# A change to a kernel

A Trainium2 kernel in Tile. Each change is traced through the code before it is run; then its result is given, and at the end why.

## The inputs

From the reference program:

~~~python
D_MODEL = 2048
BATCH = 1
SEQ = 256
DEPTH = 2
HEAD_DIM = 128
MIX_WIDTH = D_MODEL
A_HEADS = 4
A_NOPE = 128
A_ROPE = 64
A_V = 128
Q_LORA_RANK = 448
KV_LORA_RANK = 512
B_HEADS = 6
B_KV_HEADS = 2
B_GROUP = B_HEADS // B_KV_HEADS
GRID_W = 64
C_HEADS = 6
C_BRANCHES = ((128, 1), (512, 4), (2048, 16))
D_FF = 4 * D_MODEL
ROPE_THETA = 10000.0
Q_BLOCK = 128
EPS = 1e-6
NEG_INF = -1e30
IN_SIZES = (Q_LORA_RANK, KV_LORA_RANK, A_ROPE,
            B_HEADS * HEAD_DIM, B_KV_HEADS * HEAD_DIM, B_KV_HEADS * HEAD_DIM,
            C_HEADS * HEAD_DIM, C_HEADS * HEAD_DIM, C_HEADS * HEAD_DIM)
IN_WIDTH = sum(IN_SIZES)
OUT_SIZES = (A_HEADS * A_V, B_HEADS * HEAD_DIM, C_HEADS * HEAD_DIM)
kernel_name = "hymba_style_mla_gqa2d_dilated_encoder"
_drawn_inputs = setup_inputs
def setup_inputs(seed: int = 0) -> dict:
    key = jax.random.key(seed)
    ks = jax.random.split(key, 16)
    f32 = jnp.float32
    def nrm(k, shape, scale):
        return jax.random.normal(k, shape, f32) * scale
    def gain(k, shape):
        return 1.0 + 0.02 * jax.random.normal(k, shape, f32)
    return {
        "x": jax.random.normal(ks[0], (BATCH, SEQ, D_MODEL), f32),
        "ln1_g": gain(ks[1], (DEPTH, D_MODEL)),
        "w_in": nrm(ks[2], (DEPTH, D_MODEL, IN_WIDTH), D_MODEL ** -0.5),
        "g_q_a": gain(ks[3], (DEPTH, Q_LORA_RANK)),
        "w_uq": nrm(ks[4], (DEPTH, Q_LORA_RANK, A_HEADS * (A_NOPE + A_ROPE)), Q_LORA_RANK ** -0.5),
        "g_kv_a": gain(ks[5], (DEPTH, KV_LORA_RANK)),
        "w_ukv": nrm(ks[6], (DEPTH, KV_LORA_RANK, A_HEADS * (A_NOPE + A_V)), KV_LORA_RANK ** -0.5),
        "g_qn_b": gain(ks[7], (DEPTH, HEAD_DIM)),
        "g_kn_b": gain(ks[8], (DEPTH, HEAD_DIM)),
        "g_out": gain(ks[9], (DEPTH, MIX_WIDTH)),
        "w_out": nrm(ks[10], (DEPTH, MIX_WIDTH, D_MODEL), MIX_WIDTH ** -0.5),
        "ln2_g": gain(ks[11], (DEPTH, D_MODEL)),
        "w_ff1": nrm(ks[12], (DEPTH, D_MODEL, D_FF), D_MODEL ** -0.5),
        "w_ff2": nrm(ks[13], (DEPTH, D_FF, D_MODEL), D_FF ** -0.5),
        "ln_f_g": gain(ks[14], (D_MODEL,)),
    }
def setup_inputs(seed=0):
    import zlib
    import numpy as np
    out = dict(_drawn_inputs(seed))
    spreads = {}
    factors = {'g_q_a': 8.0,
     'g_kv_a': 4.593,
     'g_qn_b': 6.376,
     'g_kn_b': 6.73,
     'g_out': 2.99,
     'ln2_g': 3.117,
     'ln_f_g': 2.822}
    for name, (base, spread) in spreads.items():
        noise = np.random.default_rng([zlib.crc32(name.encode()), seed]).standard_normal(out[name].shape)
        drawn = base * np.exp(spread * noise) if base else spread * noise
        out[name] = __import__('jax').numpy.asarray(drawn.astype(out[name].dtype))
    for name, factor in factors.items():
        out[name] = (out[name] * factor).astype(out[name].dtype)
    return out
~~~

## The kernel

This version passes the check below.

~~~python
import math
from collections import defaultdict
from contextlib import ExitStack
import concourse.bass as bass
import concourse.tile as tile
from concourse import mybir
from concourse.masks import make_identity
from concourse._compat import with_exitstack
F32 = mybir.dt.float32
F32R = mybir.dt.float32r
AF = mybir.ActivationFunctionType
ALU = mybir.AluOpType
AX = mybir.AxisListType
PSUM = bass.MemoryType.PSUM
P = 128
T = 256
D = 2048
KT = 16
DEPTH = 2
EPS = 1e-6
NG = 58
HL_BUFS = 5
RAW_BUFS = 5
WARM = 12
def split_chunks(n):
    return [n] if n <= 1024 else [n // 2, n // 2]
GROUP = {"s": 0, "a": 0, "b": 0, "u": 1, "v": 0, "c": 0, "o": 2, "p": 2, "w": 2, "f": 3, "g": 4}
NGROUP = 5
def layer_units():
    names = [f"s{c}" for c in range(4)] + [f"a{m}" for m in range(4, 8)]
    names += ["b0", "b1", "un", "b2", "b3", "ur", "b4", "b5", "uk", "b6", "b7", "uv"]
    names += [f"v{k}" for k in range(8)]
    names += [f"c{m}" for m in range(12)]
    names += [f"o{m}" for m in range(8)]
    names += [f"p{m}" for m in range(8, 16)]
    names += [f"w{j}" for j in range(4)]
    for q in range(4):
        names += [f"f{16 * q + m}" for m in range(16)]
        names += [f"g{16 * q + m}" for m in range(16)]
    cols = {"ur": 1024, "o": 1280, "w": 1536}
    return [(n, cols.get(n, cols.get(n[0], 2048))) for n in names]
UNITS = layer_units()
POS = {n: i for i, (n, _) in enumerate(UNITS)}
X2_ORDER = list(range(8, 16)) + list(range(8))
@with_exitstack
def kernel_body(
    ctx: ExitStack,
    tc: tile.TileContext,
    xin: bass.AP,
    ws: list,
    gains: bass.AP,
    tabs: bass.AP,
    out: bass.AP,
):
    nc = tc.nc
    pe, act, dve, pool, sp = nc.tensor, nc.scalar, nc.vector, nc.gpsimd, nc.sync
    ctx.enter_context(tc.manual_schedule())
    const = ctx.enter_context(tc.tile_pool(name="const", bufs=1))
    sb = ctx.enter_context(tc.tile_pool(name="sb", bufs=1))
    ps = ctx.enter_context(tc.tile_pool(name="ps", bufs=1, space=PSUM))
    uid = [0]
    def nm(s):
        uid[0] += 1
        return f"{s}_{uid[0]}"
    def ring(dt=F32):
        return sb.tile([P, 512], dt, tag="ring", name=nm("ring"), bufs=29)
    def hxt():
        return sb.tile([P, 512], F32R, tag="hx", name=nm("hx"), bufs=16)
    def t1k():
        return sb.tile([P, T], F32, tag="t", name=nm("t"), bufs=6)
    def z2():
        return sb.tile([P, 512], F32, tag="z2", name=nm("z2"), bufs=3)
    def stat(n):
        return sb.tile([P, n], F32, tag=f"st{n}", name=nm("st"), bufs=8)
    def accbank():
        return ps.tile([P, 512], F32, tag="acc", name=nm("acc"), bufs=4)
    def attbank():
        return ps.tile([P, 512], F32, tag="att", name=nm("att"), bufs=3)
    units = [(l,) + u for l in range(DEPTH) for u in UNITS]
    chunks = []
    unit_chunks = []
    off = defaultdict(int)
    for (l, name, n) in units:
        ids = []
        g = l * NGROUP + GROUP[name[0]]
        for c in split_chunks(n):
            ids.append(len(chunks))
            chunks.append((g, off[g], c))
            off[g] += P * c
        unit_chunks.append(ids)
    raw_t, hi_t, lo_t = {}, {}, {}
    loaded = [0]
    splitted = [0]
    def load_to(c):
        while loaded[0] < min(c, len(chunks)):
            k = loaded[0]
            g, o, n = chunks[k]
            t = sb.tile([P, 1024], F32, tag="raw", name=nm("raw"), bufs=RAW_BUFS)
            sp.dma_start(out=t[:, :n], in_=ws[g][o:o + P * n].rearrange("(p n) -> p n", n=n))
            raw_t[k] = t
            loaded[0] += 1
    def split_to(c):
        while splitted[0] < min(c, len(chunks)):
            k = splitted[0]
            load_to(k + 1)
            n = chunks[k][2]
            t = raw_t.pop(k)
            hi = sb.tile([P, 1024], F32R, tag="hi", name=nm("hi"), bufs=HL_BUFS)
            lo = sb.tile([P, 1024], F32R, tag="lo", name=nm("lo"), bufs=HL_BUFS)
            act.activation(out=hi[:, :n], in_=t[:, :n], func=AF.Copy)
            dve.tensor_tensor(out=lo[:, :n], in0=t[:, :n], in1=hi[:, :n].bitcast(F32), op=ALU.subtract)
            hi_t[k], lo_t[k] = hi, lo
            splitted[0] += 1
            load_to(splitted[0] + RAW_BUFS)
    ones = const.tile([P, P], F32, name="ones")
    pool.memset(ones, 1.0)
    small = ps.tile([P, 512], F32, name="small")
    for _ in range(WARM):
        pe.matmul(small[:, :P], ones, ones, start=True, stop=True)
    g_sb = const.tile([P, 2 * NG + 16], F32, name="g_sb")
    act.dma_start(out=g_sb, in_=gains)
    xt = [const.tile([P, 2 * T], F32, name=f"xt{g}") for g in range(8)]
    for g in range(8):
        sp.dma_start(out=xt[g], in_=xin[g])
        load_to(min(g + 1, RAW_BUFS))
    ident = const.tile([P, P], F32, name="ident")
    make_identity(nc, ident)
    nhalf = const.tile([P, 16], F32, name="nhalf")
    pool.memset(nhalf, -0.5)
    def xs(m):
        return xt[m // 2][:, (m % 2) * T:(m % 2 + 1) * T]
    def gcol(l, base, k):
        c = l * NG + base + k
        return g_sb[:, c:c + 1]
    G_LN1, G_LN2, G_OUT, G_QA, G_KVA, G_QN, G_KN = 0, 16, 32, 48, 52, 56, 57
    def scaled_split(dst, src, g):
        act.activation(out=dst[:, :T], in_=src, func=AF.Copy, scale=g)
        dve.scalar_tensor_tensor(out=dst[:, T:], in0=src, scalar=g, in1=dst[:, :T].bitcast(F32),
                                 op0=ALU.mult, op1=ALU.subtract)
    def new_acc():
        return sb.tile([P, T], F32, tag="sacc", name=nm("sacc"), bufs=3)
    def add_sq(acc, src, first, n=P):
        if first:
            pool.tensor_tensor(out=acc[:n], in0=src, in1=src, op=ALU.mult)
            return
        s = sb.tile([P, 512], F32, tag="sq", name=nm("sq"), bufs=2)
        pool.tensor_tensor(out=s[:n, :T], in0=src, in1=src, op=ALU.mult)
        pool.tensor_tensor(out=acc[:n], in0=acc[:n], in1=s[:n, :T], op=ALU.add)
    nsum = [0]
    def sums_tile():
        nsum[0] += 1
        c = 16 * (nsum[0] % 8)
        return small[:, c:c + 16]
    def token_sums(b, col, src):
        for tb in range(2):
            pe.matmul(b[:, col + tb:col + tb + 1], src[:, tb * P:(tb + 1) * P], ones[:, 0:1],
                      start=True, stop=True)
    def rsqrt_mean(sums, n, w):
        ms = stat(w)
        r = stat(w)
        dve.tensor_scalar(out=ms, in0=sums, scalar1=1.0 / n, scalar2=EPS, op0=ALU.mult, op1=ALU.add)
        pool.tensor_tensor(out=r, in0=ms, in1=nhalf[:, :w], op=ALU.pow)
        return r
    def bcast_diag(r):
        d = t1k()
        for i in range(2):
            dve.tensor_scalar(out=d[:, i * P:(i + 1) * P], in0=ident, scalar1=r[:, i:i + 1], scalar2=None,
                              op0=ALU.mult)
        return d
    def bcast_mm(d):
        b = small[:, T:]
        for i in range(2):
            pe.matmul(b[:, i * P:(i + 1) * P], ones, d[:, i * P:(i + 1) * P], start=True, stop=True)
        return b
    def bcast_copy(b):
        t = rb_tile()
        act.activation(out=t, in_=b, func=AF.Copy)
        return t
    def rb_tile():
        return sb.tile([P, T], F32, tag="rb", name=nm("rb"), bufs=3)
    def zevac(acc, dst):
        t = t1k()
        act.activation(out=t, in_=acc[:, T:], func=AF.Copy)
        dve.tensor_tensor(out=dst, in0=acc[:, :T], in1=t, op=ALU.add)
    def resid3(acc, m):
        t = t1k()
        act.activation(out=t, in_=acc[:, T:], func=AF.Copy)
        dve.tensor_tensor(out=xs(m), in0=acc[:, :T], in1=xs(m), op=ALU.add)
        pool.tensor_tensor(out=xs(m), in0=xs(m), in1=t, op=ALU.add)
    def resid(acc, m):
        dve.tensor_tensor(out=xs(m), in0=acc[:, :T], in1=xs(m), op=ALU.add)
        dve.tensor_tensor(out=xs(m), in0=acc[:, T:], in1=xs(m), op=ALU.add)
    sched = defaultdict(list)
    nslots = len(units)
    per_layer = nslots // DEPTH
    slot_pe = {}
    slot_ev = {}
    def wtile(i, t, w=P):
        ids = unit_chunks[i]
        per = chunks[ids[0]][2] // w
        c = ids[t // per]
        o = (t % per) * w
        return hi_t[c][:, o:o + w], lo_t[c][:, o:o + w]
    def mm_tile(i, t0, srcs, acc):
        n = len(srcs)
        for k in range(n):
            h, lo = wtile(i, t0 + k)
            s = srcs[k]
            pe.matmul(acc, h, s, start=k == 0, stop=False)
            pe.matmul(acc[:, T:], lo, s[:, :T], start=False, stop=k == n - 1)
    def layer(l):
        base = l * per_layer
        st = layer_state[l]
        def at(name, pos, f, d=0):
            i = POS[name] if isinstance(name, str) else name
            sched[base + i + d, pos].append(f)
        def define(name, f, e):
            slot_pe[base + POS[name]], slot_ev[base + POS[name]] = f, e
        hx = st["hx"]
        def load_tables():
            st["ta"] = ring()
            act.dma_start(out=st["ta"], in_=tabs[0])
            st["tb"] = ring()
            act.dma_start(out=st["tb"], in_=tabs[1])
        def gain_tables():
            for k, gi in (("tbq", G_QN), ("tbk", G_KN)):
                t = ring()
                dve.tensor_scalar(out=t, in0=st["tb"], scalar1=gcol(l, gi, 0), scalar2=None, op0=ALU.mult)
                st[k] = t
        def rope32(z, tab):
            zc = z.rearrange("p (a t) -> p a t", t=T)
            t1 = z2()
            t2 = z2()
            c = tab[:, 0:T].unsqueeze(1).to_broadcast([P, 2, T])
            s_ = tab[:, T:2 * T].unsqueeze(1).to_broadcast([P, 2, T])
            v1 = t1.rearrange("p (a t) -> p a t", t=T)
            v2 = t2.rearrange("p (a t) -> p a t", t=T)
            for eng, d, s in ((dve, 96, 64), (pool, 0, 32), (pool, 32, 0), (pool, 64, 96)):
                eng.tensor_tensor(out=v2[d:d + 32], in0=zc[s:s + 32], in1=s_[s:s + 32], op=ALU.mult)
            pool.tensor_tensor(out=v1, in0=zc, in1=c, op=ALU.mult)
            return t1, t2
        def rope_add(t1, t2):
            d = ring()
            dve.tensor_tensor(out=d, in0=t1, in1=t2, op=ALU.add)
            return d
        def gemm_acc(name, t0, srcs, acc=None):
            if acc is None:
                acc = accbank()
            mm_tile(base + POS[name], t0, srcs, acc)
            return acc
        at("s1", "post", load_tables)
        at("s3", "post", gain_tables)
        def a_ev(m, acc):
            if m == 0:
                st["cq"], st["ckv"] = [], []
                st["accq"], st["acckv"] = new_acc(), new_acc()
            z = t1k()
            zevac(acc, z)
            d = ring(F32R)
            if m < 4:
                scaled_split(d, z, gcol(l, G_QA, m))
                st["cq"].append(d)
                if m < 3:
                    add_sq(st["accq"], z, m == 0)
                else:
                    add_sq(st["accq"], z[0:64], False, 64)
                    st["kr"] = sb.tile([P, T], F32, tag="kr", name=nm("kr"), bufs=1)
                    dve.tensor_copy(out=st["kr"][64:128], in_=z[64:128])
            else:
                scaled_split(d, z, gcol(l, G_KVA, m - 4))
                st["ckv"].append(d)
                add_sq(st["acckv"], z, m == 4)
        def mk_s(c):
            def f():
                if c == 0:
                    st["accs"] = [accbank() for _ in range(4)]
                for k in range(4):
                    s = hx[4 * c + k]
                    for m in range(4):
                        h, lo = wtile(base + POS[f"s{c}"], 4 * k + m)
                        a = st["accs"][m]
                        pe.matmul(a, h, s, start=c + k == 0, stop=False)
                        pe.matmul(a[:, T:], lo, s[:, :T], start=False, stop=c + k == 6)
            def e():
                if c == 3:
                    for m in range(4):
                        a_ev(m, st["accs"][m])
            define(f"s{c}", f, e)
        def mk_a(m):
            def f():
                st["acc"] = gemm_acc(f"a{m}", 0, hx, attbank() if m < 6 else None)
            define(f"a{m}", f, lambda: a_ev(m, st["acc"]))
        for m in range(4):
            mk_s(m)
            mk_a(4 + m)
        def sums(key, *srcs):
            def f():
                b = st["sum_" + key] = sums_tile()
                for i, s in enumerate(srcs):
                    token_sums(b, 2 * i, s())
            return f
        def diag(key):
            def f():
                st["diag"] = bcast_diag(st[key])
            return f
        def bmm():
            st["bc"] = bcast_mm(st["diag"])
        def bcp(key):
            def f():
                st[key] = bcast_copy(st["bc"])
            return f
        def r1_fin():
            r1 = st["r1"] = rsqrt_mean(st["sum_x"][:, 0:2], D, 2)
            st["r1sq"], st["r1h"] = stat(2), stat(2)
            dve.tensor_tensor(out=st["r1sq"], in0=r1, in1=r1, op=ALU.mult)
            dve.tensor_scalar(out=st["r1h"], in0=r1, scalar1=1.0 / math.sqrt(128), scalar2=None, op0=ALU.mult)
        at("a6", "ext", sums("x", lambda: st["accx"]))
        at("a7", "pre", r1_fin)
        at("a7", "post", diag("r1"))
        at("a7", "ext", bmm)
        at("b0", "pre", bcp("r1b"))
        def kpe():
            z, ta = st["kr"], st["ta"]
            k = ring()
            t1, t2 = t1k(), t1k()
            pool.tensor_tensor(out=t1[64:128], in0=z[64:128], in1=ta[64:128, 0:T], op=ALU.mult)
            dve.tensor_tensor(out=t2[64:96], in0=z[96:128], in1=ta[96:128, T:], op=ALU.mult)
            dve.tensor_tensor(out=t2[96:128], in0=z[64:96], in1=ta[64:96, T:], op=ALU.mult)
            dve.tensor_tensor(out=t1[64:128], in0=t1[64:128], in1=t2[64:128], op=ALU.add)
            dve.tensor_tensor(out=k[64:128, :T], in0=t1[64:128], in1=st["r1b"][64:128], op=ALU.mult)
            act.activation(out=k[0:64, :T], in_=k[64:128, :T], func=AF.Copy)
            st["kpe"] = k
        at("b0", "post", kpe)
        def rq_fin():
            b = st["sum_q"]
            t, r = stat(4), stat(4)
            dve.scalar_tensor_tensor(out=t[:, 0:2], in0=b[:, 0:2], scalar=1.0 / 448, in1=st["r1sq"],
                                     op0=ALU.mult, op1=ALU.mult)
            dve.scalar_tensor_tensor(out=t[:, 2:4], in0=b[:, 2:4], scalar=1.0 / 512, in1=st["r1sq"],
                                     op0=ALU.mult, op1=ALU.mult)
            dve.tensor_scalar(out=t, in0=t, scalar1=EPS, scalar2=None, op0=ALU.add)
            pool.tensor_tensor(out=r, in0=t, in1=nhalf[:, :4], op=ALU.pow)
            st["rq_r"] = r
        def rq_fin2():
            r = st["rq_r"]
            st["rqh"], st["rkv"] = stat(2), stat(2)
            dve.scalar_tensor_tensor(out=st["rqh"], in0=r[:, 0:2], scalar=1.0 / math.sqrt(192), in1=st["r1"],
                                     op0=ALU.mult, op1=ALU.mult)
            dve.tensor_tensor(out=st["rkv"], in0=r[:, 2:4], in1=st["r1"], op=ALU.mult)
        at("b0", "ext", sums("q", lambda: st["accq"], lambda: st["acckv"]))
        at("b1", "pre", rq_fin)
        at("b1", "post", rq_fin2)
        at("b1", "post", diag("rkv"))
        at("b1", "ext", bmm)
        at("un", "pre", bcp("rkvb"))
        def mk_b(m):
            def f():
                st["acc"] = gemm_acc(f"b{m}", 0, hx)
            def e():
                if m == 0:
                    st["bq"] = []
                    st["ssb"] = stat(16)
                if m % 2 == 0:
                    st["zb"] = z2()
                zevac(st["acc"], st["zb"][:, (m % 2) * T:(m % 2 + 1) * T])
            define(f"b{m}", f, e)
        for m in range(8):
            mk_b(m)
        def b_sq():
            s = st["sqb"] = sb.tile([P, 512], F32, tag="sq", name=nm("sq"), bufs=2)
            pool.tensor_tensor(out=s, in0=st["zb"], in1=st["zb"], op=ALU.mult)
        def b_rope(p):
            st["br", p] = rope32(st["zb"], st["tbq"] if p < 3 else st["tbk"])
        def b_rope2(p):
            st["bq"].append(rope_add(*st["br", p]))
        def b_sum_copy(p):
            dve.tensor_copy(out=st["ssb"][:, 4 * p:4 * p + 4], in_=st["sum_b"][:, 0:4])
        for p, name in enumerate(("un", "ur", "uk", "uv")):
            at(name, "pre", b_sq)
            at(name, "mid", lambda p=p: b_rope(p))
            at(name, "mid", lambda p=p: b_rope2(p), 1)
            at(name, "ext", sums("b", lambda: st["sqb"], lambda: st["sqb"][:, T:]))
            at(name, "pre", lambda p=p: b_sum_copy(p), 1)
        def rb_fin():
            ssv = st["ssb"].rearrange("p (h t) -> p h t", t=2)
            t, r = stat(16), stat(16)
            tv = t.rearrange("p (h t) -> p h t", t=2)
            r1sq = st["r1sq"].unsqueeze(1).to_broadcast([P, 8, 2])
            dve.scalar_tensor_tensor(out=tv, in0=ssv, scalar=1.0 / 128, in1=r1sq, op0=ALU.mult, op1=ALU.mult)
            dve.tensor_scalar(out=t, in0=t, scalar1=EPS, scalar2=None, op0=ALU.add)
            pool.tensor_tensor(out=r, in0=t, in1=nhalf[:, :16], op=ALU.pow)
            st["rb_r"] = r
        def rb_fin2():
            rv = st["rb_r"].rearrange("p (h t) -> p h t", t=2)
            r1 = st["r1"].unsqueeze(1)
            rs = st["rbh"] = stat(16)
            rsv = rs.rearrange("p (h t) -> p h t", t=2)
            dve.scalar_tensor_tensor(out=rsv[:, 0:6], in0=rv[:, 0:6], scalar=1.0 / math.sqrt(128),
                                     in1=r1.to_broadcast([P, 6, 2]), op0=ALU.mult, op1=ALU.mult)
            dve.tensor_tensor(out=rsv[:, 6:8], in0=rv[:, 6:8], in1=r1.to_broadcast([P, 2, 2]), op=ALU.mult)
            st["rk0"], st["rk1"] = rs[:, 12:14], rs[:, 14:16]
        def kb_scale(j):
            def f():
                b = bcast_copy(st["bc"])
                k = st["bq"][3][:, j * T:(j + 1) * T]
                pool.tensor_tensor(out=k, in0=k, in1=b, op=ALU.mult)
            return f
        at("v0", "pre", rb_fin)
        at("v0", "post", rb_fin2)
        for j in range(2):
            at(f"v{j}", "post", diag(f"rk{j}"))
            at(f"v{j}", "ext", bmm)
            at(f"v{j + 1}", "pre", kb_scale(j))
        def un_pe():
            st["accs"] = [gemm_acc("un", 4 * h, st["cq"]) for h in range(4)]
        def un_ev(j):
            d = ring()
            for k in range(2):
                zevac(st["accs"][2 * j + k], d[:, k * T:(k + 1) * T])
            st.setdefault("qn", []).append(d)
        def ur_pe():
            st["accs"] = [gemm_acc("ur", 4 * j, st["cq"]) for j in range(2)]
        def ur_ev():
            st["zr"] = z2()
            for k in range(2):
                zevac(st["accs"][k], st["zr"][:, k * T:(k + 1) * T])
        def ur_rope():
            st["qrr"] = rope32(st["zr"], st["ta"])
        def ur_rope2():
            st["qr"] = rope_add(*st["qrr"])
        def uk_pe():
            st["accs"] = [gemm_acc("uk", 4 * h, st["ckv"]) for h in range(4)]
        def uk_ev(j):
            d = ring()
            for k in range(2):
                s = d[:, k * T:(k + 1) * T]
                zevac(st["accs"][2 * j + k], s)
                pool.tensor_tensor(out=s, in0=s, in1=st["rkvb"], op=ALU.mult)
            st.setdefault("kn", []).append(d)
        def v_mm(name, srcs, k0, kt):
            for k in range(4):
                h, lo = wtile(base + POS[name], k, 512)
                s = srcs[k0 + k]
                first, last = k0 + k == 0, k0 + k == kt - 1
                for tb in range(2):
                    a = st["accv"][tb]
                    sh = s[:, tb * P:(tb + 1) * P]
                    sl = s[:, T + tb * P:T + (tb + 1) * P]
                    pe.matmul(a, sh, h, start=first, stop=False)
                    pe.matmul(a, sh, lo, start=False, stop=False)
                    pe.matmul(a, sl, h, start=False, stop=last)
        def v_ev(scale):
            vs = [ring(), ring()]
            for tb in range(2):
                act.activation(out=vs[tb], in_=st["accv"][tb], func=AF.Copy, scale=scale[:, tb:tb + 1])
            return vs
        def uv_pe():
            st["accv"] = [accbank(), accbank()]
            v_mm("uv", st["ckv"], 0, 4)
        def uv_ev():
            st["va"] = v_ev(st["rkv"])
        define("un", un_pe, lambda: un_ev(1))
        at("un", "post", lambda: un_ev(0))
        define("ur", ur_pe, ur_ev)
        define("uk", uk_pe, lambda: uk_ev(1))
        at("uk", "post", lambda: uk_ev(0))
        define("uv", uv_pe, uv_ev)
        at("b4", "mid", ur_rope)
        at("b5", "mid", ur_rope2)
        def mk_v(k):
            def f():
                if k % 4 == 0:
                    st["accv"] = [accbank(), accbank()]
                v_mm(f"v{k}", hx, (k % 4) * 4, 16)
            def e():
                if k % 4 == 3:
                    st.setdefault("v", []).append(v_ev(st["r1"]))
            define(f"v{k}", f, e)
        for k in range(8):
            mk_v(k)
        def c_tables():
            src = ring()
            act.dma_start(out=src, in_=tabs[2])
            st["tc"] = src
            st["mask"] = ring()
            act.dma_start(out=st["mask"], in_=tabs[3])
        def c_tables2():
            st["cc"], st["sc"] = ring(), ring()
            for t, o in ((st["cc"], 0), (st["sc"], T)):
                src = st["tc"][:, o:o + T]
                dve.tensor_copy(out=t[:, :T], in_=src)
                dve.tensor_tensor(out=t[:, T:], in0=src, in1=st["r1b"], op=ALU.mult)
        at("uv", "post", c_tables)
        at("v2", "post", c_tables2)
        def mk_c(m):
            def f():
                st["acc"] = gemm_acc(f"c{m}", 0, hx)
            def e():
                if m == 0:
                    st["cqk"] = []
                if m % 2 == 0:
                    st["zc"] = z2()
                zevac(st["acc"], st["zc"][:, (m % 2) * T:(m % 2 + 1) * T])
            define(f"c{m}", f, e)
        def c_rope():
            z = st["zc"]
            t1, t2 = z2(), z2()
            pool.tensor_tensor(out=t1, in0=z, in1=st["cc"], op=ALU.mult)
            for eng, d, s in ((dve, 0, 64), (pool, 64, 0)):
                eng.tensor_tensor(out=t2[d:d + 64], in0=z[s:s + 64], in1=st["sc"][s:s + 64], op=ALU.mult)
            st["crr"] = t1, t2
        def c_rope2():
            st["cqk"].append(rope_add(*st["crr"]))
        for m in range(12):
            mk_c(m)
        for h in range(6):
            at(POS["c0"] + 2 * h + 2, "pre", c_rope)
            at(POS["c0"] + 2 * h + 2, "post", c_rope2)
        def s_mm(g, h, hs):
            b = hs["s"] = attbank()
            for tb in range(2):
                o = b[:, tb * T:(tb + 1) * T]
                ts_ = slice(tb * P, (tb + 1) * P)
                if g == "A":
                    c0 = (h % 2) * T
                    q = st["qn"][h // 2][:, c0:c0 + T]
                    k = st["kn"][h // 2][:, c0:c0 + T]
                    r0 = (h % 2) * 64
                    qr = st["qr"][r0:r0 + 64, (h // 2) * T:(h // 2 + 1) * T]
                    kr = st["kpe"][r0:r0 + 64, :T]
                    pe.matmul(o, q[:, ts_], k, start=True, stop=False)
                    pe.matmul(o, qr[:, ts_], kr, start=False, stop=True)
                elif g == "B":
                    q = st["bq"][h // 2][:, (h % 2) * T:(h % 2 + 1) * T]
                    k = st["bq"][3][:, (h // 3) * T:(h // 3 + 1) * T]
                    pe.matmul(o, q[:, ts_], k, start=True, stop=True)
                else:
                    qk = st["cqk"][h]
                    pe.matmul(o, qk[:, ts_], qk[:, T:], start=True, stop=True)
        def s_max(g, h, hs):
            p = hs["p"] = sb.tile([P, 512], F32, tag="pp", name=nm("p"), bufs=3)
            b = hs["s"]
            mx, nb = stat(2), stat(2)
            pv, bv = p.rearrange("p (a t) -> p a t", t=T), b.rearrange("p (a t) -> p a t", t=T)
            if g == "C":
                for tb in range(2):
                    dve.scalar_tensor_tensor(out=pv[:, tb], in0=bv[:, tb], scalar=st["r1h"][:, tb:tb + 1],
                                             in1=st["mask"][:, tb * T:(tb + 1) * T], op0=ALU.mult, op1=ALU.add)
                dve.tensor_reduce(out=mx, in_=pv, axis=AX.X, op=ALU.max)
                dve.tensor_scalar(out=nb, in0=mx, scalar1=-1.0, scalar2=None, op0=ALU.mult)
                hs["sc"], hs["src"] = None, p
            else:
                sc = st["rqh"] if g == "A" else st["rbh"][:, 2 * h:2 * h + 2]
                dve.tensor_reduce(out=mx, in_=bv, axis=AX.X, op=ALU.max)
                dve.scalar_tensor_tensor(out=nb, in0=mx, scalar=-1.0, in1=sc, op0=ALU.mult, op1=ALU.mult)
                hs["sc"], hs["src"] = sc, b
            hs["nb"] = nb
        def s_exp(hs):
            den = hs["den"] = stat(2)
            sc = hs["sc"]
            for tb in range(2):
                act.activation(out=hs["p"][:, tb * T:(tb + 1) * T], in_=hs["src"][:, tb * T:(tb + 1) * T],
                               func=AF.Exp, bias=hs["nb"][:, tb:tb + 1],
                               scale=1.0 if sc is None else sc[:, tb:tb + 1], accum_out=den[:, tb:tb + 1])
        def s_norm(hs):
            rec = stat(2)
            dve.reciprocal(out=rec, in_=hs["den"])
            for tb in range(2):
                o = hs["p"][:, tb * T:(tb + 1) * T]
                dve.tensor_scalar(out=o, in0=o, scalar1=rec[:, tb:tb + 1], scalar2=None, op0=ALU.mult)
        def transp(hs):
            b = hs["tb"] = attbank()
            p = hs["p"]
            for kb in range(2):
                for tb in range(2):
                    pe.transpose(b[:, kb * T + tb * P:kb * T + (tb + 1) * P],
                                 p[:, tb * T + kb * P:tb * T + (kb + 1) * P], ident)
        def t_copy(hs):
            t = hs["pt"] = sb.tile([P, 512], F32, tag="pp", name=nm("pt"), bufs=3)
            act.activation(out=t, in_=hs["tb"], func=AF.Copy)
        def pv_mm(g, h, hs):
            b = hs["pv"] = attbank()
            for kb in range(2):
                if g == "A":
                    v = st["va"][kb][:, h * P:(h + 1) * P]
                elif g == "B":
                    v = st["v"][0][kb][:, (h // 3) * P:(h // 3 + 1) * P]
                else:
                    c = 2 + h
                    v = st["v"][c // 4][kb][:, (c % 4) * P:(c % 4 + 1) * P]
                pe.matmul(b[:, :T], v, hs["pt"][:, kb * T:(kb + 1) * T], start=kb == 0, stop=kb == 1)
        def o_ev(g, h, hs):
            o = sb.tile([P, T], F32, tag="o", name=nm("o"), bufs=8)
            act.activation(out=o, in_=hs["pv"][:, :T], func=AF.Copy)
            if h == 0:
                st["o" + g] = []
                st["acc" + g] = new_acc()
            add_sq(st["acc" + g], o, h == 0)
            st["o" + g].append(o)
        heads = [("A", h, POS["b7"] + h) for h in range(4)]
        heads += [("B", h, POS["v2"] + h) for h in range(6)]
        heads += [("C", h, POS["c2"] + 2 * h) for h in range(6)]
        for (g, h, s) in heads:
            hs = {}
            at(s + 2, "ext", lambda g=g, h=h, hs=hs: pv_mm(g, h, hs))
            at(s + 1, "ext", lambda hs=hs: transp(hs))
            at(s, "ext", lambda g=g, h=h, hs=hs: s_mm(g, h, hs))
            at(s + 3, "pre", lambda g=g, h=h, hs=hs: o_ev(g, h, hs))
            at(s + 2, "pre", lambda hs=hs: t_copy(hs))
            at(s + 1, "pre", lambda g=g, h=h, hs=hs: s_max(g, h, hs))
            at(s + 1, "mid", lambda hs=hs: s_exp(hs))
            at(s + 1, "mid", lambda hs=hs: s_norm(hs))
        def grp_fin(g, n):
            st["r" + g] = rsqrt_mean(st["sum_" + g][:, 0:2], n, 2)
        def grp_mix(g, h, kt):
            o = st["o" + g][h]
            dve.scalar_tensor_tensor(out=o, in0=o, scalar=gcol(l, G_OUT, kt), in1=st["rb" + g], op0=ALU.mult,
                                     op1=ALU.mult)
            d = ring(F32R)
            act.activation(out=d[:, :T], in_=o, func=AF.Copy)
            pool.tensor_tensor(out=d[:, T:], in0=o, in1=d[:, :T].bitcast(F32), op=ALU.subtract)
            st.setdefault("mixed", {})[kt] = d
        for (g, name, n, k0, per) in (("A", "v4", 4, 0, 2), ("B", "c2", 6, 4, 2), ("C", "o3", 6, 10, 2)):
            s = POS[name]
            at(s, "ext", sums(g, lambda g=g: st["acc" + g]))
            at(s + 1, "pre", lambda g=g, n=n: grp_fin(g, n * P))
            at(s + 1, "post", diag("r" + g))
            at(s + 1, "ext", bmm)
            at(s + 2, "pre", bcp("rb" + g))
            for h in range(n):
                at(s + 2 + h // per, "post", lambda g=g, h=h, kt=k0 + h: grp_mix(g, h, kt))
        def x_hi(m, nst, gbase, nl):
            if gbase is None:
                return
            d = hxt()
            act.activation(out=d[:, :T], in_=xs(m), func=AF.Copy, scale=gcol(nl, gbase, m))
            nst["hx"].append(d)
        def x_lo(m, nst, gbase, nl):
            if gbase is None:
                return
            d = nst["hx"][m if gbase == G_LN1 else X2_ORDER.index(m)]
            dve.scalar_tensor_tensor(out=d[:, T:], in0=xs(m), scalar=gcol(nl, gbase, m),
                                     in1=d[:, :T].bitcast(F32), op0=ALU.mult, op1=ALU.subtract)
        def x_sq(m, first, nst, gbase):
            if first:
                nst["accx"] = new_acc()
            s = nst["accx"] if first else sb.tile([P, 512], F32, tag="sq", name=nm("sq"), bufs=2)
            act.activation(out=s[:, :T], in_=xs(m), func=AF.Square)
            if not first:
                pool.tensor_tensor(out=nst["accx"], in0=nst["accx"], in1=s[:, :T], op=ALU.add)
            if gbase is None:
                c = DEPTH * NG + m
                dve.tensor_scalar(out=xs(m), in0=xs(m), scalar1=g_sb[:, c:c + 1], scalar2=None, op0=ALU.mult)
        def next_x(name, ms, first, nst, gbase, nl):
            if name is None:
                for m in ms:
                    x_hi(m, nst, gbase, nl)
                for m in ms:
                    x_lo(m, nst, gbase, nl)
                for m in ms:
                    x_sq(m, False, nst, gbase)
                return
            for m in ms:
                at(name, "post", lambda m=m: x_hi(m, nst, gbase, nl), 1)
                at(name, "post", lambda m=m: x_lo(m, nst, gbase, nl), 1)
                at(name, "post", lambda m=m: x_sq(m, first, nst, gbase), 1)
        st2 = {"hx": []}
        def mk_o(m):
            def f():
                st["acc"] = gemm_acc(f"o{m}", 0, [st["mixed"][k] for k in range(10)])
            define(f"o{m}", f, lambda: resid(st["acc"], m))
        def mk_p(m):
            def f():
                st["acc"] = gemm_acc(f"p{m}", 0, [st["mixed"][k] for k in range(16)])
            define(f"p{m}", f, lambda: resid3(st["acc"], m))
            next_x(f"p{m}", [m], m == 8, st2, G_LN2, l)
        def mk_w(j):
            def f():
                st["accs"] = [gemm_acc(f"w{j}", 6 * k, [st["mixed"][10 + c] for c in range(6)]) for k in range(2)]
            def e():
                for k in range(2):
                    (resid if j == 3 else resid3)(st["accs"][k], 2 * j + k)
                if j == 3:
                    next_x(None, [6, 7], False, st2, G_LN2, l)
            define(f"w{j}", f, e)
            if j < 3:
                next_x(f"w{j}", [2 * j, 2 * j + 1], False, st2, G_LN2, l)
        for m in range(8):
            mk_o(m)
        for m in range(8, 16):
            mk_p(m)
        for j in range(4):
            mk_w(j)
        def mk_f(i):
            m = i % 16
            def f():
                st2["acc", m] = gemm_acc(f"f{i}", 0, st2["hx"])
            def ev():
                acc = st2.pop(("acc", m))
                if m == 0:
                    st2["u"] = []
                z = t1k()
                zevac(acc, z)
                dve.scalar_tensor_tensor(out=z, in0=z, scalar=0.0, in1=st2["r2b"], op0=ALU.max, op1=ALU.mult)
                d = ring(F32R)
                act.activation(out=d[:, :T], in_=z, func=AF.Square)
                pool.tensor_tensor(out=z, in0=z, in1=z, op=ALU.mult)
                dve.tensor_tensor(out=d[:, T:], in0=z, in1=d[:, :T].bitcast(F32), op=ALU.subtract)
                st2["u"].append(d)
            if i < 2:
                define(f"f{i}", f, lambda: None)
                at("f2", "post", ev)
            else:
                define(f"f{i}", f, ev)
        def r2_sum():
            st2["sum"] = sums_tile()
            token_sums(st2["sum"], 0, st2["accx"])
        def r2_fin():
            st["r2"] = rsqrt_mean(st2["sum"][:, 0:2], D, 2)
        def r2_cp():
            st2["r2b"] = bcast_copy(st["bc"])
        at("f0", "ext", r2_sum)
        at("f1", "pre", r2_fin)
        at("f1", "post", diag("r2"))
        at("f1", "ext", bmm)
        at("f2", "pre", r2_cp)
        def mk_g(i):
            q, m = divmod(i, 16)
            def f():
                st["acc"] = gemm_acc(f"g{i}", 0, st2["u"])
            nxt = (layer_state[l + 1], G_LN1, l + 1) if l + 1 < DEPTH else (final_state, None, None)
            def e():
                resid(st["acc"], m)
                if i == 63:
                    next_x(None, [m], False, *nxt)
            define(f"g{i}", f, e)
            if 48 <= i < 63:
                next_x(f"g{i}", [m], m == 0, *nxt)
        for i in range(64):
            mk_f(i)
            mk_g(i)
    layer_state = [{"hx": []} for _ in range(DEPTH)]
    final_state = {}
    for l in range(DEPTH):
        layer(l)
    st0 = layer_state[0]
    st0["accx"] = new_acc()
    for m in range(KT):
        d = hxt()
        scaled_split(d, xs(m), gcol(0, G_LN1, m))
        st0["hx"].append(d)
        add_sq(st0["accx"], xs(m), m == 0)
        if m % 2:
            split_to(min((m + 1) // 2, HL_BUFS))
    def run(i, pos):
        for f in sched.pop((i, pos), ()):
            f()
    for i in range(nslots):
        slot_pe[i]()
        run(i, "pre")
        target = unit_chunks[i][0] + HL_BUFS
        if i + 1 < nslots:
            target = max(target, unit_chunks[i + 1][-1] + 1)
        split_to(min(target, splitted[0] + 1))
        run(i, "mid")
        split_to(target)
        run(i, "post")
        slot_ev[i]()
        run(i, "ext")
    assert not sched
    b = sums_tile()
    token_sums(b, 0, final_state["accx"])
    r = rsqrt_mean(b[:, 0:2], D, 2)
    rfb = bcast_copy(bcast_mm(bcast_diag(r)))
    for j in (6, 0, 1, 2, 7, 3, 4, 5):
        vv = xt[j].rearrange("p (a t) -> p a t", t=T)
        eng = pool if j >= 6 else dve
        eng.tensor_tensor(out=vv, in0=vv, in1=rfb.unsqueeze(1).to_broadcast([P, 2, T]), op=ALU.mult)
        q = act if j % 2 else sp
        q.dma_start(out=out[j], in_=xt[j])
def _tables():
    import numpy as np
    def inv(dim):
        e = -np.arange(0, dim, 2, dtype=np.float32) / np.float32(dim)
        return np.power(10000.0, e.astype(np.float64)).astype(np.float32)
    pos = np.arange(T, dtype=np.float32)
    row = np.repeat(np.arange(T // 64, dtype=np.float32), 64)
    col = np.tile(np.arange(64, dtype=np.float32), T // 64)
    p = np.arange(P)
    def cs(ang, second):
        a = ang.astype(np.float64)
        s = np.sin(a)
        s[second] = -s[second]
        return np.concatenate([np.cos(a), s], axis=1).astype(np.float32)
    i64 = inv(64)[p % 32][:, None]
    ta = cs(i64 * pos[None, :], p % 64 >= 32)
    tb = cs(i64 * np.where((p < 64)[:, None], row[None, :], col[None, :]).astype(np.float32), p % 64 >= 32)
    tcc = cs(inv(128)[p % 64][:, None] * pos[None, :], p >= 64)
    i = np.arange(T)[:, None]
    j = np.arange(T)[None, :]
    d = j - i
    cnt = np.zeros((T, T))
    for w, dil in ((128, 1), (512, 4), (2048, 16)):
        cnt += (d % dil == 0) & (np.abs(d) // dil <= w // (2 * dil))
    mk = np.where(cnt > 0, np.log(np.maximum(cnt, 1)), -1e30).astype(np.float32)
    mk = np.concatenate([mk[:P], mk[P:]], axis=1)
    return np.ascontiguousarray(np.stack([ta, tb, tcc, mk]))
def _weights(inp):
    import numpy as np
    parts = [[] for _ in range(DEPTH * NGROUP)]
    def mcols(w, starts, kt):
        blk = [w[:, s:s + P].reshape(kt, P, P).transpose(1, 0, 2).reshape(P, kt * P) for s in starts]
        return np.concatenate(blk, axis=1)
    def put_in(g, a):
        n = a.shape[1]
        o = 0
        for c in split_chunks(n):
            parts[g].append(np.ascontiguousarray(a[:, o:o + c]).reshape(-1))
            o += c
    for l in range(DEPTH):
        win, wuq, wukv = inp["w_in"][l], inp["w_uq"][l], inp["w_ukv"][l]
        wo, f1, f2 = inp["w_out"][l], inp["w_ff1"][l], inp["w_ff2"][l]
        first = np.concatenate([win[:, :448], win[:, 960:1024]], axis=1)
        b_cols = [1024 + P * i for i in range(6)] + [1792, 1920]
        c_cols = [s for h in range(6) for s in (2304 + P * h, 3072 + P * h)]
        vcat = np.concatenate([win[:, 2048:2304], win[:, 3840:4608]], axis=1)
        uq = np.concatenate([wuq, np.zeros((64, wuq.shape[1]), wuq.dtype)], axis=0)
        uqr = np.concatenate([uq[:, h * 192 + 128:h * 192 + 192] for h in range(4)], axis=1)
        uv = np.concatenate([wukv[:, h * 256 + 128:h * 256 + 256] for h in range(4)], axis=1)
        f1p = f1.reshape(KT, P, -1)[X2_ORDER].reshape(D, -1)
        for name, n in UNITS:
            kind = name[0]
            i = int(name[1:]) if kind != "u" else 0
            def put(a, g=l * NGROUP + GROUP[kind]):
                put_in(g, a)
            if kind == "s":
                put(first[i * 512:(i + 1) * 512].reshape(4, P, 512).transpose(1, 0, 2).reshape(P, 2048))
            elif kind == "a":
                put(mcols(win, [448 + P * (i - 4)], 16))
            elif kind == "b":
                put(mcols(win, [b_cols[i]], 16))
            elif kind == "c":
                put(mcols(win, [c_cols[i]], 16))
            elif name == "un":
                put(mcols(uq, [h * 192 for h in range(4)], 4))
            elif name == "ur":
                put(mcols(uqr, [0, P], 4))
            elif name == "uk":
                put(mcols(wukv, [h * 256 for h in range(4)], 4))
            elif name == "uv":
                put(uv.reshape(4, P, 512).transpose(1, 0, 2).reshape(P, 2048))
            elif kind == "v":
                blk = vcat[(i % 4) * 512:(i % 4 + 1) * 512, (i // 4) * 512:(i // 4 + 1) * 512]
                put(blk.reshape(4, P, 512).transpose(1, 0, 2).reshape(P, 2048))
            elif kind == "o":
                put(mcols(wo[:1280], [P * i], 10))
            elif kind == "p":
                put(mcols(wo, [P * i], 16))
            elif kind == "w":
                put(mcols(wo[1280:], [2 * P * i, 2 * P * i + P], 6))
            elif kind == "f":
                put(mcols(f1p, [P * i], 16))
            elif kind == "g":
                q, m = divmod(i, 16)
                put(mcols(f2[q * D:(q + 1) * D], [P * m], 16))
    return [np.concatenate(p) for p in parts]
def _gains(inp):
    import numpy as np
    cols = []
    for l in range(DEPTH):
        cols += [inp["ln1_g"][l].reshape(16, P).T, inp["ln2_g"][l].reshape(16, P).T,
                 inp["g_out"][l].reshape(16, P).T]
        qa = inp["g_q_a"][l]
        cols.append(np.concatenate([qa, np.zeros(64, qa.dtype)]).reshape(4, P).T)
        cols.append(inp["g_kv_a"][l].reshape(4, P).T)
        cols += [inp["g_qn_b"][l].reshape(P, 1), inp["g_kn_b"][l].reshape(P, 1)]
    cols.append(inp["ln_f_g"].reshape(16, P).T)
    return np.ascontiguousarray(np.concatenate(cols, axis=1))
def kernel(**inputs):
    import numpy as np
    import concourse.bacc as bacc
    from concourse.bass_utils import run_bass_kernel_spmd
    inp = {k: np.asarray(v) for k, v in inputs.items()}
    x = inp["x"][0]
    arrays = {
        "xin": np.ascontiguousarray(x.T.reshape(8, 2, P, T).transpose(0, 2, 1, 3).reshape(8, P, 2 * T)),
        "gains": _gains(inp),
        "tabs": _tables(),
    }
    for i, w in enumerate(_weights(inp)):
        arrays[f"w{i}"] = w
    nc = bacc.Bacc("TRN2", target_bir_lowering=False, num_devices=1)
    a = {n: nc.dram_tensor(f"in_{n}_dram", v.shape, mybir.dt.from_np(v.dtype), kind="ExternalInput").ap()
         for n, v in arrays.items()}
    o = nc.dram_tensor("out_0_dram", (8, P, 2 * T), F32, kind="ExternalOutput").ap()
    ws = [a[f"w{i}"] for i in range(DEPTH * NGROUP)]
    with tile.TileContext(nc) as tc:
        kernel_body(tc, a["xin"], ws, a["gains"], a["tabs"], o)
    r = run_bass_kernel_spmd(nc, [{f"in_{n}_dram": v for n, v in arrays.items()}], core_ids=[0])
    o = r.results[0]["out_0_dram"].reshape(8, P, 2, T).transpose(3, 0, 2, 1).reshape(1, T, D)
    return np.ascontiguousarray(o)
~~~

## The check

Each version is built for the chip and then run in the instruction-level simulator with its race detector on. The run must end, and the outputs must be finite and agree with the reference within bounds. A version can fail by a data race, a semaphore race, a deadlock, NaN or inf, wrong values, a read of memory that it has not written, or a refusal by the build. The simulator fills memory that was never written with NaN and refuses most reads of bytes that still belong to an earlier tile. Tile gives a tile its slot at its first write; tiles of one tag take their slots in the order in which the code first writes them, while other ready work may be reordered; a deadlock over slots is found when the kernel is built.

## Change 1, to the kernel above

~~~diff
--- before.py
+++ after.py
@@ -69,7 +69,7 @@
     def t1k():
         return sb.tile([P, T], F32, tag="t", name=nm("t"), bufs=6)
     def z2():
-        return sb.tile([P, 512], F32, tag="z2", name=nm("z2"), bufs=3)
+        return sb.tile([P, 512], F32, tag="z2", name=nm("z2"), bufs=4)
     def stat(n):
         return sb.tile([P, n], F32, tag=f"st{n}", name=nm("st"), bufs=8)
     def accbank():
@@ -378,7 +378,7 @@
         for p, name in enumerate(("un", "ur", "uk", "uv")):
             at(name, "pre", b_sq)
             at(name, "mid", lambda p=p: b_rope(p))
-            at(name, "mid", lambda p=p: b_rope2(p), 1)
+            at(name, "pre", lambda p=p: b_rope2(p), 2)
             at(name, "ext", sums("b", lambda: st["sqb"], lambda: st["sqb"][:, T:]))
             at(name, "pre", lambda p=p: b_sum_copy(p), 1)
         def rb_fin():
@@ -466,7 +466,7 @@
         at("uk", "post", lambda: uk_ev(0))
         define("uv", uv_pe, uv_ev)
         at("b4", "mid", ur_rope)
-        at("b5", "mid", ur_rope2)
+        at("b6", "pre", ur_rope2)
         def mk_v(k):
             def f():
                 if k % 4 == 0:
@@ -590,7 +590,7 @@
                     v = st["v"][c // 4][kb][:, (c % 4) * P:(c % 4 + 1) * P]
                 pe.matmul(b[:, :T], v, hs["pt"][:, kb * T:(kb + 1) * T], start=kb == 0, stop=kb == 1)
         def o_ev(g, h, hs):
-            o = sb.tile([P, T], F32, tag="o", name=nm("o"), bufs=8)
+            o = sb.tile([P, T], F32, tag="o", name=nm("o"), bufs=6)
             act.activation(out=o, in_=hs["pv"][:, :T], func=AF.Copy)
             if h == 0:
                 st["o" + g] = []
~~~

### Trace

1. Hunks in order.
 - `z2()`: tag "z2" goes from 3 to 4 bufs, 512 fp32 = 2 KiB per partition each, so +2 KiB.
 - `b_rope2(p)` moves from slot name+1 "mid" to slot name+2 "pre"; it reads t1, t2 (z2) and writes a ring tile appended to `st["bq"]`.
 - `ur_rope2` moves from b5 "mid" to b6 "pre"; it reads `st["qrr"]`, writes ring tile `st["qr"]`.
 - tag "o" goes from 8 to 6 bufs, 1 KiB each, so -2 KiB.

2. Space. +2048 - 2048 = 0 bytes per partition. The total is that of the passing code.

3. Slot order around the B part: b0 b1 un b2 b3 ur b4 b5 uk b6 b7 uv v0 v1 .... Within a slot: slot_pe, pre, mid, post, slot_ev, ext. b_rope: un mid (p=0), ur mid (1), uk mid (2), uv mid (3). b_rope2 now: b3 pre, b5 pre, b7 pre, v1 pre. Is `st["br", p]` keyed? Yes, by p; no overwrite. `st["qrr"]` is written at b4 mid and read at b6 pre, with nothing between rewriting it.

4. z2 allocation order by first write: b0 ev zb0; un mid t1,t2 (p0); b2 ev zb1; b3 pre add releases p0; ur mid t1,t2 (p1); ur ev zr; b4 mid t1,t2 (ur); b4 ev zb2; b5 pre add p1; uk mid t1,t2 (p2); b6 pre ur_rope2; b6 ev zb3; b7 pre add p2; uv mid (p3); v1 pre add p3. zb0's last readers are b_sq and b_rope at un.

5. Does any first write need a slot whose last reader comes later in code on the same engine? With 4 slots: zb0=s0; p0 t1,t2 = s1,s2 ; zb1=s3 (b2 ev). Fine. b3 pre reads s1,s2. ur mid p1: needs two from s0 (free after p0 rope), s1, s2; takes two of them. Then live: zb1, p1 t1, t2. ur ev zr: fourth slot; zb1 also dies after ur mid. Live: p1 t1,t2 and zr, one free.

6. b4 mid, ur rope: needs two new tiles, t1 and t2. Live at that point: p1 t1, t2 (released by b_rope2(1), now at b5 pre), zr (its reader is this rope itself). That is three live plus two needed = five, against four slots. Would p1 be released earlier? Slot of ur is index i; ur+1 = b4, ur+2 = b5. The old place was b4 "mid", offset 1.

7. Within b4 mid, the old order: `at("b4","mid",b_rope2(1))` was registered before `at("b4","mid",ur_rope)`, so p1's add ran first, leaving zr + t1 + t2 = 3 of 3. In the new code the add `dve.tensor_tensor(out=d, in0=t1, in1=t2...)` comes at b5 pre, after ur_rope in code.

8. Which write blocks? `for eng, d, s in ((dve, 96, 64), (pool, ...))` writes v2 first, via dve, so t2 takes the one free slot. Then `pool.tensor_tensor(out=v1, in0=zc, in1=c...)` first-writes t1 and needs a fifth slot. Slots: p1 t1, p1 t2, zr, ur t2. zr is read by that very instruction, so cannot free before it; ur t2 is read with t1 by rope_add later; p1 t1 and t2 free on the add at b5 pre.

9. Could the p1 add go ahead of the blocked pool write? It is on dve and depends only on p1's rope and a ring slot. The body enters `tc.manual_schedule()`, so the code's order is presumably kept per engine; the blocked instruction is on pool, the add on dve. Between them on dve in code: zevac of b4, whose `out=dst` is a new z2 tile zb2 (b4 ev). That first write of zb2 on z2 comes after t1 in tag order, so it waits behind t1, and it sits on dve ahead of the b5 pre add. Hence pool t1 waits for the add; the add waits on dve behind zevac; zevac needs a z2 slot, after t1's.

10. Even if zb2 went before t1, it would need a slot: p1 t1, p1 t2, zr, ur t2 are all taken; zr needs t1's instruction. So the zb2 write cannot get one either, and the add sits behind it in DVE order. A cycle closes unless DVE work is reordered past it; the first writes of one tag keep code order, but the add writes "ring", so reordering is not strictly excluded by that statement. With manual_schedule, code order per engine is the natural reading.

11. The "o" tag with 6: group B has 6 heads, A has 4. A's o tiles are read by grp_mix at v6 ("v4"+2) and v7, two each. B heads start at v2; B h0 o_ev is at v5 pre, h1 v6 pre, h2 v7 pre, h3 c0 pre. At v5 live: A 4 + B0 = 5; v6 pre B1 = 6; v6 post frees A0,A1; v7 pre B2 = 5; then v7 post frees the rest; up to B5 at c2 pre = 6. B mix c4 post frees 2, c5 2, c6 2. C0 o_ev at c5 pre: fits; C1 at c7. C's six are mixed from o5. Six holds exactly.

12. Ring: the delayed `d` allocations shift by half a slot; un_ev and ur_ev allocations remain around them, and 29 bufs with no longer lifetime changes little. b_rope2(3) at v1 pre precedes `kb_scale(0)` at v1 pre? kb_scale reads `st["bq"][3]`; b_rope2 was registered earlier, so it runs first. v2 pre heads B come later. `st["qr"]` at b6 is before b7 ext s_mm. Those close.

13. Forecast: the moved add holds two z2 slots across ur_rope, five tiles against four slots at b4, and the build finds a slot cycle. It precedes anything else in the layer.

Verdict before the run: it deadlocks (chance of passing: 4 in 100).

### Result

The version deadlocked.

~~~text
DeadlockException: Deadlock detected!
Tile z2_228_1087 (needed by I-1093, InstTensorTensor from kernel.py::240) is waiting for a slot of tag 'z2' of pool 'sb' (bufs=4); all of that tag's slots are held by z2_216_1023, z2_217_1024, z2_221_1036, z2_229_1088.
Tile raw_236_1137 (needed by I-1138, InstDMACopy from kernel.py::99) is waiting for a slot of tag 'raw' of pool 'sb' (bufs=5); all of that tag's slots are held by raw_205_986, raw_208_992, raw_215_1021, raw_220_1034, raw_227_1085.
Tile acc_243_1166 (needed by I-1167, InstMatmult from kernel.py::209) is waiting for a slot of tag 'acc' of pool 'ps' (bufs=4); all of that tag's slots are held by acc_224_1047, acc_232_1098, acc_241_1148, acc_242_1157.
If the tiles on a line above must be live at the same time, raise bufs= for their tag or give some of them another tag.
  line 897, in kernel: with tile.TileContext(nc) as tc:
~~~

## Trying a fix

Steps 6 to 8 found it: z2_228 is `ur_rope`'s t1, wanted by I-1093; z2_216, z2_217 are p1's pair, z2_221 is zr, z2_229 is t2. `ur_rope` is to follow p1's moved add, and `ur_rope2` is to precede uk's `b_rope(2)`, where the count is otherwise five again.

~~~diff
--- before.py
+++ after.py
@@ -466,6 +466,6 @@
         at("uk", "post", lambda: uk_ev(0))
         define("uv", uv_pe, uv_ev)
-        at("b4", "mid", ur_rope)
-        at("b6", "pre", ur_rope2)
+        at("b5", "mid", ur_rope)
+        at("uk", "pre", ur_rope2)
         def mk_v(k):
             def f():
~~~

At b5 mid the z2 tiles are zb2, zr and the two rope tiles, exactly four; p1's pair left at b5 pre. At uk mid they are zb2 and p2's pair. B4's zb2 also fits beside p1's pair and zr. The ring allocation order is unchanged, no space is added, and `st["qr"]` exists before b7 ext. The remaining risk is tag o, which peaks at exactly six of six at v6 and c2. Chance of passing: 92 in 100.

The patched version passed the check.

The run confirms that `bufs=4` for z2 and `bufs=6` for o suffice with this order; it was not run on a chip. The patch cures the fault, but it does not test the second count of five, at uk "mid", by itself. The try's "The ring allocation order is unchanged" holds only against the passing kernel: in change 1 `ur_rope2` took its ring tile after the two of `uk_ev`, and the patch puts it back before them. The try's list of peaks for tag o also leaves out o3 "pre", where C's sixth tile again makes six. The patch gives up part of the delay: `ur_rope2` comes one slot earlier than in change 1, and only half a slot after `ur_rope`, where the passing kernel left a full one.

## Why change 1 failed

By the terms of the check, a tile gets its slot at its first write, and one tag's tiles are first written in code order. A slot never frees when its last reader is queued behind a first write that cannot go ahead until that slot frees. Here `ur_rope`'s t1, on `pool`, found no slot; zb2's first write, on `dve`, comes after t1's in the tag's order and found none either; and p1's add, which would free two, was queued on `dve` behind it. Before the change, `b_rope2(1)` at b4 "mid" was registered ahead of `ur_rope`, and `ur_rope2` at b5 "mid" preceded `b_rope(2)`, so three slots sufficed.

On a chip. The build stops while the instructions are being ordered, so no program exists and nothing reaches a chip.

The trace in hindsight. Steps 6 to 8 decided it: three live tiles plus two against four slots, with t2 granted and t1 refused. Step 9's "presumably kept per engine" and step 10's "natural reading" were guesses about order; the deadlock settles that the add did not get past the blocked work. The trace stopped at b4 and did not count uk "mid", where the ur pair, held until b6 "pre", would have met `zb` and p2's pair.

Step 12 is false in "shift by half a slot" for `ur_rope2`: b5 "mid" to b6 "pre" crosses uk, so it is one and a half slots. It is loose in "v2 pre heads B": the first B `s_mm` is at v2 "ext", while `kb_scale(1)` is at v2 "pre". It also names `ur_ev` wrongly among the ring allocations: `ur_ev` takes a z2 tile, `zr`, and no ring tile. None of these touches the outcome. Step 11's count of six "o" tiles holds, and the patched version passed with that tag at six.

To carry over. When a change delays the instruction that last reads a tag's tiles, recount that tag's live tiles at every first write it now falls behind. If a write finds no slot, check whether the delayed reader waits, by its engine's order or through other instructions, for that write or for a later first write of the tag.
